# Transformer block with convolution branch, top-k sparse attention and gated feed-forward

A Trainium2 kernel in raw Bass, and a series of changes to it. Each change is traced through the code, then its result is given.

The kernel walks `ORDER`, a list of phases per group of 512 rows: phase A makes the projections, the convolution branch and the top-k search, phase C the attention, merge and residual, and phase F the feed-forward network. Weights stream in chunks through the two slots of `RAW`; the scalar engine makes the high part in `WH`, gpsimd the low part in `WL`, and the tensor engine multiplies with both. In phase C the vector engine and gpsimd build masks in `M`, scores go to PSUM, and exponentials are transposed and split into high and low halves held in `PT` and, for half of the entries, in `WL`. Many views share bytes, so one buffer serves several phases. Each engine runs its own instruction stream, and counted semaphores such as `w_hi`, `w_lo`, `pt_used` and `att_done` order the streams.

## The inputs

The reference program's inputs, by name, type and shape:

~~~text
x: float32 [1, 2048, 1024]
norm_mix: float32 [1, 1024]
w_in: float32 [1, 1024, 4296]
b_gate: float32 [1, 2048]
conv_w: float32 [1, 31, 512]
conv_b: float32 [1, 512]
conv_ln_g: float32 [1, 512]
conv_ln_b: float32 [1, 512]
w_conv_out: float32 [1, 512, 1024]
w_attn_out: float32 [1, 512, 1024]
w_out: float32 [1, 1024, 1024]
norm_ffn: float32 [1, 1024]
w_ffn_gate: float32 [1, 1024, 2816]
w_ffn_up: float32 [1, 1024, 2816]
w_ffn_down: float32 [1, 2816, 1024]
norm_final: float32 [1024]
~~~

## The kernel

This version passes the check below. Parts that the changes do not touch are left out, as marked.

~~~python
import concourse.bass as bass
from concourse import mybir
from concourse.bass import ds
from contextlib import ExitStack
def build_block(nc, A):
    f32, f32r = mybir.dt.float32, mybir.dt.float32r
    i32 = mybir.dt.int32
    ALU, ACT, AX = mybir.AluOpType, mybir.ActivationFunctionType, mybir.AxisListType
    P = 128
    SEQ, D = A["x"].shape[1], A["x"].shape[2]
    CC = A["conv_b"].shape[1]
    TAPS = A["conv_w"].shape[1]
    DFF = A["w_ffn_gate"].shape[2]
    HEADS, DH, TOPK = 8, 64, 256
    RMS_EPS, LN_EPS = 1e-6, 1e-5
    ROWS = 512
    GROUPS = SEQ // ROWS
    RT = ROWS // P
    KD = D // P
    KC = CC // P
    NF = DFF // P
    PARTS = [8, 8, 6]
    assert sum(PARTS) == NF
    ROUNDS = TOPK // 8
    MARK = -3.0e38
    MASKED = -3.0e37
    BIG = 1.0e30
    COL_A, COL_GT = 0, CC
    COL_Q = 2 * CC
    COL_KV = COL_Q + HEADS * DH
    COL_QI = COL_KV + 2 * DH
    COL_KIWI = COL_QI + HEADS * DH
    COL_GA = COL_KIWI + DH + HEADS
    COL_GB = COL_GA + D
    N_CONV, N_Q, N_GATE, N_CO = 2 * KC, 2 * HEADS * DH // P, KD, KC
    A_CONV, A_Q = 0, N_CONV
    A_KV = A_Q + N_Q
    A_KIWI = A_KV + 1
    A_GB = A_KIWI + 1
    A_GA = A_GB + N_GATE
    A_CO = A_GA + N_GATE
    LEN = {"A": A_CO + N_CO, "C": HEADS * DH // P + KD, "F": 3 * NF}
    ORDER = [("A", 0), ("C", 0)]
# ... lines 44 to 46 left out
    BASE, TOTAL = {}, 0
    for ph in ORDER:
        BASE[ph] = TOTAL
        TOTAL += LEN[ph[0]]
        assert LEN[ph[0]] % 2 == 0
    def blocks(g):
        return range(RT * g, RT * g + RT)
    def picks(b):
        return (b + 1) * P > TOPK
    def units(b):
        n = (b + 1) * P
        return [(s, min(512, n - s)) for s in range(0, n, 512)]
    IDX_UNITS = [sum(HEADS * len(units(b)) for b in blocks(g) if picks(b)) for g in range(GROUPS)]
    PICKED = [sum(picks(b) for b in blocks(g)) for g in range(GROUPS)]
# ... lines 61 to 65 left out
    wout_v = A["w_out"][0].rearrange("(k p) n -> p k n", p=P)
    wg_v = A["w_ffn_gate"][0].rearrange("(k p) n -> p k n", p=P)
    wu_v = A["w_ffn_up"][0].rearrange("(k p) n -> p k n", p=P)
    wd_v = A["w_ffn_down"][0].rearrange("(k p) n -> p k n", p=P)
    gb_dram = nc.dram_tensor("gate_b_scratch", (GROUPS, P, KD, ROWS), f32, kind="Internal").ap()
    ma_dram = nc.dram_tensor("conv_branch_scratch", (GROUPS, P, KD, ROWS), f32, kind="Internal").ap()
    x1_dram = nc.dram_tensor("x1_scratch", (GROUPS, P, RT, D), f32, kind="Internal").ap()
    qs_dram = nc.dram_tensor("q_scratch", (GROUPS, P, HEADS, ROWS), f32, kind="Internal").ap()
    ctx = ExitStack()
    with ctx:
        def sb(name, shape, dt):
            return ctx.enter_context(nc.sbuf_tensor(name, shape, dt))
        def region(first, second):
            with nc.sbuf_tensor(*first) as a:
                pass
            return a, sb(*second)
        def sem(name):
            return ctx.enter_context(nc.semaphore(name))
        attn, HT = region(("attn", [P, 2 * KD * ROWS], f32), ("HT", [P, 2, KD, ROWS], f32r))
        GAIN = attn[:, 6 * ROWS:8 * ROWS]
        NY = attn[:, KD * ROWS:2 * KD * ROWS].rearrange("p (t d) -> p t d", t=RT)
        att = attn[:, 0:4 * ROWS].rearrange("p (j n) -> p j n", j=4)
        rsb = attn[:, 4 * ROWS:4 * ROWS + 2 * P].rearrange("p (s n) -> p s n", s=2)
        bcs = attn[:, 4 * ROWS + 2 * P:4 * ROWS + 4 * P].rearrange("p (s n) -> p s n", s=2)
        probs, HF = region(("probs", [P, 4 * SEQ], f32), ("HF", [P, 2, KD, ROWS], f32r))
        XR, QS = region(("XR", [P, RT, D], f32), ("QS", [P, HEADS, ROWS], f32r))
        YS, QI = region(("YS", [P, RT, D], f32), ("QI", [P, HEADS, ROWS], f32r))
        M = QI[:, :, :].rearrange("p (m a) n -> p m (a n)", m=2)
        ATS = QI[:, :, :].rearrange("p (m a) n -> p m a n", m=2)
        KH = sb("KH", [P, SEQ], f32r)
        KL = sb("KL", [P, SEQ], f32r)
        IH = sb("IH", [P, SEQ], f32r)
        IL = sb("IL", [P, SEQ], f32r)
        VV = sb("VV", [P, 2, SEQ // P, DH], f32r)
        WH = sb("WH", [P, 2, 1024], f32r)
        WL = sb("WL", [P, 2, 1024], f32r)
        RAW = sb("RAW", [P, 2, 1024], f32)
        TMP, PT = region(("TMP", [P, 4, 512], f32), ("PT", [P, 2, 2, 512], f32r))
        W = sb("W", [P, KC * (ROWS + TAPS - 1) + KC * ROWS + KD * ROWS], f32)
        XT = W[:, 0:RT * D].rearrange("p (t d) -> p t d", t=RT)
        XN = W[:, RT * D:(RT + 2) * D].rearrange("p (t d) -> p t d", t=2)
        W_USED = (RT + 2) * D
        GW = ROWS + TAPS - 1
        GLU = W[:, 0:KC * GW].rearrange("p (c n) -> p c n", c=KC)
        ACC = W[:, KC * GW:KC * GW + KC * ROWS].rearrange("p (c n) -> p c n", c=KC)
        SGA = W[:, KC * GW + KC * ROWS:].rearrange("p (c n) -> p c n", c=KD)
        SC = W[:, 0:RT * SEQ].rearrange("p (t n) -> p t n", t=RT)
        GB = W[:, 0:KD * ROWS].rearrange("p (c n) -> p c n", c=KD)
        MA = W[:, KD * ROWS:2 * KD * ROWS].rearrange("p (c n) -> p c n", c=KD)
        HIST = sb("HIST", [P, KC, TAPS - 1], f32)
        ident = sb("ident", [P, P], f32)
        identr = sb("identr", [P, P], f32r)
        meanm = sb("meanm", [P, P], f32)
        ones = sb("ones", [P, DH], f32)
        upper = sb("upper", [P, P], f32)
        dist = sb("dist", [P, 512], f32)
# ... lines 122 to 131 left out
        cnt, count, room = sb("cnt", [P, RT, 2], f32), sb("count", [P, RT], f32), sb("room", [P, RT], f32)
        carry = sb("carry", [P, 1], f32)
        part_max = sb("part_max", [P, 2, 4], f32)
        mx = sb("mx", [P, 4, 2], f32)
        den = sb("den", [P, 4, 2, 4], f32)
        rs = sb("rs", [P, 2, 2], f32)
        PS = ctx.enter_context(nc.psum_tensor("PS", [P, 8, 512], f32))
        V_MIX, V_FFN, V_BG, V_CB, V_LG, V_LB = 0, 8, 16, 32, 36, 40
# ... lines 140 to 155 left out
        bit_step = sem("bit_step")
        marked, m0_ready, m_ready, s_psum, max_done, exp_done = sem("keys_marked"), sem("first_mask_ready"), sem("mask_ready"), sem("s_psum"), sem("max_done"), sem("exp_done")
        pt_psum, pt_hi, pt_ready, pt_used = sem("pt_psum"), sem("pt_hi"), sem("pt_ready"), sem("pt_used")
        rsb_ready, pv_psum, bc_done, att_done = sem("rsb_ready"), sem("pv_psum"), sem("bc_copied"), sem("att_done")
        at_hi, at_ready = sem("at_hi"), sem("at_ready")
        gm_in, mg_sum, mg_hi, mg_ready = sem("gates_in"), sem("merged_sum"), sem("merged_hi"), sem("merged_ready")
# ... lines 162 to 165 left out
        def ways(g):
            return (4, 2) if g < 2 else (2, 1)
        def prob(g, i, e):
            held = ways(g)[0]
            n = 2 * SEQ // held
            at = (i % held * 2 + e) * n
            return probs[:, at:at + n]
        def slots(g):
            out, at = [], {}
            for i in range(PAIRS):
                n = RT * g + i // (HEADS // 2) + 1
                mid = min(n, 2 * ((n + 3) // 4))
                for half, (a, z) in enumerate(((0, mid), (mid, n))):
                    at[i, half] = range(len(out), len(out) + (z - a + 1) // 2)
                    out += [(i, k, min(2, z - k)) for k in range(a, z, 2)]
            return out, at
        PAIRS = RT * HEADS // 2
        PT_BASE = [sum(len(slots(a)[0]) for a in range(g)) for g in range(GROUPS)]
        EXP_BASE = [sum(2 * PAIRS * (a + 1) for a in range(g)) for g in range(GROUPS)]
        def pt_end(g, i):
            return PT_BASE[g] + slots(g)[1][i, 1].stop
        def pt_hl(k, part, w):
            s = k % 4
            return PT[:, s, part, 0:w] if s < 2 else WL[:, s - 2, part * 512:part * 512 + w]
        MASK_BASE = [sum((RT - 1) * (a + 1) for a in range(g)) for g in range(GROUPS)]
        def att_j(j):
            return att[:, j, 0:ROWS]
        block = ctx.enter_context(nc.Block())
        @block.sync
        def _(sp):
            def load(c, slot, dst, src):
                if not isinstance(c, int) or c >= 2:
                    sp.wait_ge(w_lo, c - 1)
                sp.dma_start(dst, src).then_inc(w_in_slot[slot], 16)
            def cols(slot, k):
                return RAW[:, slot, :].rearrange("p (k n) -> p k n", k=k)
            def store_rows(g):
                for i, t in enumerate(range(RT - 1, -1, -1)):
                    sp.wait_ge(f_gained, RT * g + i + 1)
                    sp.dma_start(out_v[:, RT * g + t, :], NY[:, t, :]).then_inc(y_out, 16)
            for ph, g in ORDER:
                c0 = BASE[ph, g]
                if ph == "A":
# ... lines 209 to 221 left out
                    with sp.Fori(0, N_CO // 2) as i:
                        for u in range(2):
                            load(c0 + A_CO + u + 2 * i, u, cols(u, KC), wco_v[:, :, ds(2 * P * u + 4 * P * i, 2 * P)])
                elif ph == "C":
                    for q in range(KC):
                        load(c0 + q, q % 2, cols(q % 2, KC), wao_v[:, :, 2 * P * q:2 * P * (q + 1)])
                        if q == 1 and g > 0:
                            store_rows(g - 1)
                    with sp.Fori(0, KD // 2) as i:
                        for u in range(2):
                            load(c0 + KC + u + 2 * i, u, cols(u, 1), wout_v[:, ds(u + 2 * i, 1), :])
                else:
                    f0 = 0
                    for n in PARTS:
# ... lines 236 to 255 left out
        def _(pool):
            steps = [0]
            def chained(ins):
                steps[0] += 1
                ins.then_inc(gstep, 1)
                pool.wait_ge(gstep, steps[0])
            def lo(c, slot):
                pool.wait_ge(w_hi, c + 1)
                nc.gpsimd.tensor_tensor(out=WL[:, slot, :], in0=RAW[:, slot, :], in1=WH[:, slot, :].bitcast(f32),
                                        op=ALU.subtract).then_inc(w_lo, 1)
            def lo_run(c0, n):
                with pool.Fori(0, n // 2) as i:
                    for u in range(2):
                        lo(c0 + u + 2 * i, u)
            chained(nc.gpsimd.memset(ident[:, :], 0.0))
            chained(nc.gpsimd.affine_select(out=ident[:, :], in_=ident[:, :], compare_op=ALU.not_equal, fill=1.0, base=0,
# ... lines 272 to 274 left out
            chained(nc.gpsimd.iota(dist[:, :], pattern=[[1, 512]], base=0, channel_multiplier=-1,
                                   allow_small_or_imprecise_dtypes=True))
            chained(nc.gpsimd.memset(upper[:, :], 0.0))
            nc.gpsimd.affine_select(out=upper[:, :], in_=upper[:, :], compare_op=ALU.is_ge, fill=MASKED, base=0,
                                    pattern=[[-1, P]], channel_multiplier=1).then_inc(consts_pool, 1)
            def hidden(n, base_h, up_to):
                pass
            h_done = 0
            y_done = 0
            for ph, g in ORDER:
                c0 = BASE[ph, g]
                if ph == "A":
                    lo_run(c0, LEN[ph])
                    continue
                if ph == "C":
                    for b in blocks(g)[1:]:
                        for s, w in units(b):
                            t = b % RT
                            pool.wait_ge(marked, MASK_BASE[g] + (t - 1) * (g + 1) + s // 512 + 1)
                            sc = SC[:, t, s:s + w]
                            chained(nc.gpsimd.tensor_scalar(sc, sc, -BIG, float(s - b * P), ALU.mult, ALU.add))
                            if t >= 2:
                                pool.wait_ge(s_psum, EXP_BASE[g] + 2 * (HEADS // 2) * (g + 1) * (t - 1))
                            nc.gpsimd.tensor_tensor(out=M[:, t % 2, s:s + w], in0=sc, in1=dist[:, 0:w], op=ALU.add).then_inc(m_ready, 1)
                    pool.wait_ge(pt_used, pt_end(g, PAIRS - 1))
                    lo_run(c0, LEN[ph])
                    continue
                for n in PARTS:
                    base_h = h_done
                    def product(j):
                        s = j % 2
                        pool.wait_ge(sg_done, base_h + j + 1)
                        pool.wait_ge(up_done, base_h + j + 1)
                        nc.gpsimd.tensor_tensor(out=TMP[:, s, :], in0=TMP[:, s, :], in1=TMP[:, 2 + s, :],
                                                op=ALU.mult).then_inc(h_prod, 1)
                    def h_lo(j):
                        pool.wait_ge(h_hi, base_h + j + 1)
                        nc.gpsimd.tensor_tensor(out=HT[:, 1, j, :], in0=TMP[:, j % 2, :], in1=HT[:, 0, j, :].bitcast(f32),
                                                op=ALU.subtract).then_inc(h_ready, 1)
                    def add_row(i):
                        t, half = RT - 1 - i // 2, i % 2
                        pool.wait_ge(y_copied, y_done // 2 + i // 2 + 1)
                        xr = XR[:, t, 512 * half:512 * half + 512]
                        nc.gpsimd.tensor_tensor(out=xr, in0=xr, in1=YS[:, t, 512 * half:512 * half + 512],
                                                op=ALU.add).then_inc(y_added, 1)
                    last_part = c0 + 3 * n == BASE[ph, g] + LEN["F"]
                    if c0 == BASE[ph, g]:
                        lo(c0, 0)
                        lo(c0 + 1, 1)
                    for j in range(n):
                        lo(c0 + 2 * j + 2, 0)
                        if j >= 1:
                            h_lo(j - 1)
                        lo(c0 + 2 * j + 3, 1)
                        product(j)
                    to_add = 2 * RT if c0 > BASE[ph, g] else 0
                    c0 += 2 * n
                    added = 0
                    for j in range(n):
                        if not (last_part and j >= n - 2):
                            lo(c0 + j + 2, (c0 + j) % 2)
                        if j == 0:
                            h_lo(n - 1)
                            if to_add:
                                pool.wait_ge(x1_in, 16 * (g + 1))
                        else:
                            upto = min(to_add, -(-to_add * j // (n - 2)))
                            while added < upto:
# ... lines 343 to 347 left out
                    c0 += n
                pool.wait_ge(f_ssq, RT * (g + 1))
                ms, y, t, hf = (ssq[:, i, 4:8] for i in range(4))
                chained(nc.gpsimd.tensor_scalar(ms, ssq[:, 3, 0:4], 1.0 / D, RMS_EPS, ALU.mult, ALU.add))
# ... lines 352 to 356 left out
                chained(nc.gpsimd.tensor_tensor(out=y, in0=y, in1=t, op=ALU.mult))
                pool.wait_ge(gain_in, 16 * (g + 1))
                for i, t in enumerate(range(RT - 1, -1, -1)):
                    chained(nc.gpsimd.tensor_scalar(NY[:, t, :], NY[:, t, :], y[:, t:t + 1], None, ALU.mult))
                    nc.gpsimd.tensor_tensor(out=NY[:, t, :], in0=NY[:, t, :], in1=GAIN, op=ALU.mult).then_inc(f_gained, 1)
        @block.scalar
        def _(act):
            def hi(c, slot):
                if isinstance(c, int) and c >= TOTAL:
                    return
                half = (c // 2 if isinstance(c, int) else None)
                act.wait_ge(w_in_slot[slot], hi_wait(c, slot))
                if not isinstance(c, int) or c >= 2:
                    act.wait_ge(w_used, c - 1)
                nc.scalar.activation(WH[:, slot, :], RAW[:, slot, :], ACT.Copy).then_inc(w_hi, 1)
            def hi_wait(c, slot):
                return (c - slot) * 8 + 16
            def used(c):
                act.wait_ge(w_used, c + 1)
# ... lines 376 to 382 left out
            N_CONSTS = 7
            n_step = [0]
            def row_ssq(t, src, dst, done):
                nc.scalar.activation(PS[:, 2 * t:2 * t + 2, :].rearrange("p a n -> p (a n)"), src, ACT.Square, accum_out=dst).then_inc(done, 1)
# ... lines 387 to 401 left out
            def transposed_hi(dst, vec, n):
                act.wait_ge(xn_used, RT * (n + 1))
                if n == 0:
                    act.wait_ge(vec_ready, 1)
                for k in range(KD):
                    nc.scalar.activation(dst[:, 0, k, :], PS[:, k, :], ACT.Copy,
                                         scale=vcol[:, vec + k:vec + k + 1]).then_inc(t_hi, 1)
            for ph, g in ORDER:
                c0 = BASE[ph, g]
                if ph == "A":
# ... lines 412 to 448 left out
                    for j, (dst, c) in enumerate(((KH, c0 + A_KV), (IH, c0 + A_KIWI))):
# ... lines 450 to 453 left out
                        nc.scalar.activation(TMP[:, 2 + j, :], PS[:, 4 + j, :], ACT.Copy,
                                             scale=1.0 if j == 0 else HEADS ** -0.5).then_inc(kv_copied, 1)
                        hi(c + 2, c % 2)
                    for d in range(KD):
# ... lines 458 to 471 left out
                    nc.scalar.activation(VV[:, 0, RT * g:RT * g + RT, :],
                                         PS[:, 4, :].rearrange("p (t d) -> p t d", t=RT)[:, :, DH:2 * DH], ACT.Copy).then_inc(v_hi, 1)
                    for d in range(KD):
                        c = c0 + A_GA + d
# ... lines 476 to 507 left out
                    for b in blocks(g):
                        if not picks(b):
                            continue
                        for h in range(HEADS):
                            for s, w in units(b):
# ... lines 513 to 515 left out
                                nc.scalar.activation(TMP[:, idx_done % 4, 0:w], PS[:, idx_done % 8, 0:w], ACT.Relu,
                                                     scale=DH ** -0.5).then_inc(idx_relu, 1)
                                idx_done += 1
                elif ph == "C":
                    table, at = slots(g)
                    held, lag = ways(g)
                    U = g + 1
                    def bc_copy(k):
                        if k < 0 or k != at[table[k][0], 1].stop - 1:
                            return
                        i = table[k][0]
                        n = PAIRS * g + i
                        act.wait_ge(pv_psum, n + 1)
                        if n >= 2:
                            act.wait_ge(att_done, 2 * (n - 1))
                        nc.scalar.activation(bcs[:, n % 2, :], PS[:, 6 + n % 2, 2 * P:3 * P], ACT.Copy).then_inc(bc_done, 1)
                    for i in range(PAIRS + lag):
                        for e in range(2):
                            banks = at[i - lag, e] if i >= lag else range(0)
                            for u in range(max(U, len(banks))):
                                if u < len(banks):
                                    k = banks[u]
                                    w = table[k][2] * 2 * P
                                    act.wait_ge(pt_psum, PT_BASE[g] + k + 1)
                                    if k >= 4:
                                        act.wait_ge(pt_used, PT_BASE[g] + k - 3)
                                    nc.scalar.activation(pt_hl(k, 0, w), PS[:, 4 + k % 2, 0:w], ACT.Copy).then_inc(pt_hi, 1)
                                    bc_copy(k - 3)
                                if u < U and i < PAIRS:
                                    h = 2 * (i % (HEADS // 2)) + e
                                    s, w = units(RT * g + i // (HEADS // 2))[u]
                                    if u == 0:
                                        act.wait_ge(max_done, 2 * (PAIRS * g + i) + e + 1)
                                        if e == 0 and i >= held:
                                            act.wait_ge(pt_psum, pt_end(g, i - held))
                                            act.wait_ge(rsb_ready, 2 * (PAIRS * g + i - held + 1))
                                    q = U * (2 * i + e) + u
                                    nc.scalar.activation(prob(g, i, e)[:, s:s + w], PS[:, q % 4, 0:w], ACT.Exp,
                                                         bias=mx[:, i % held, e:e + 1], scale=2.0 ** -(h + 1),
                                                         accum_out=den[:, i % held, e, u:u + 1]).then_inc(exp_done, 1)
                    for k in range(len(table) - 3, len(table)):
                        bc_copy(k)
                    pair_done = PAIRS * (g + 1)
                    for j in range(HEADS // 2):
                        if j == 0:
                            act.wait_ge(att_done, 2 * PAIRS * (g + 1))
                        nc.scalar.activation(ATS[:, 0, j, :], att_j(j), ACT.Copy).then_inc(at_hi, 1)
                    act.wait_ge(m_ready, MASK_BASE[g] + (RT - 1) * (g + 1))
                    for s in range(2):
                        act.wait_ge(ma_out[s], 16 * (g + 1) * KD // 2)
                    act.dma_start(GB[:, :, :], gb_dram[g]).then_inc(gm_in, 16)
                    act.dma_start(MA[:, :, :], ma_dram[g]).then_inc(gm_in, 16)
                    act.dma_start(XR[:, :, :], x_v[:, RT * g:RT * g + RT, :]).then_inc(xr_in, 16)
                    for q in range(KC):
                        c = c0 + q
                        used(c)
                        hi(c + 2, c % 2)
                        for e in range(2):
                            d = 2 * q + e
                            act.wait_ge(mg_sum, KD * g + d + 1)
                            nc.scalar.activation(HT[:, 0, d, :], GB[:, d, :], ACT.Copy).then_inc(mg_hi, 1)
                    for q in range(KD):
                        c = c0 + KC + q
                        used(c)
                        hi(c + 2, c % 2)
                    act.wait_ge(x1_done, RT * (g + 1))
                    act.dma_start(x1_dram[g], XR[:, :, :]).then_inc(x1_out, 16)
                    norm_rows(XR, None)
                    transposed_hi(HF, V_FFN, 2 * g + 1)
                else:
                    if g < GROUPS - 1:
                        act.wait_ge(qs_out, 16 * (g + 1))
# ... lines 588 to 592 left out
                    for n in PARTS:
                        base_h = h_done
                        def h_hi_part(j):
                            act.wait_ge(h_prod, base_h + j + 1)
                            nc.scalar.activation(HT[:, 0, j, :], TMP[:, j % 2, :], ACT.Copy).then_inc(h_hi, 1)
                        last_part = c0 + 3 * n == BASE[ph, g] + LEN["F"]
                        for j in range(n):
                            s = j % 2
# ... lines 601 to 619 left out
                        if not last_part:
                            if y_done:
                                act.wait_ge(y_added, 2 * y_done)
                            for i, t in enumerate(range(RT - 1, -1, -1)):
                                if i < RT - 1:
                                    act.wait_ge(y_psum, (RT - 1) * parts + i + 1)
                                else:
                                    used(c0 + n - 1)
                                    hi(c0 + n + 1, 1)
# ... lines 629 to 643 left out
        def _(dve):
            steps = [0]
            def chained(ins):
                steps[0] += 1
                ins.then_inc(dstep, 1)
                dve.wait_ge(dstep, steps[0])
# ... lines 650 to 652 left out
            def rstd_rows():
                nonlocal norms
                dve.wait_ge(ssq_done, RT * (norms + 1))
                ms, y, t = ssq[:, 1, 0:4], ssq[:, 2, 0:4], ssq[:, 3, 4:8]
                if norms == 0 or True:
                    nc.vector.tensor_scalar(ms, ssq[:, 0, 0:4], 1.0 / D, RMS_EPS, ALU.mult, ALU.add).then_inc(sqrt_done, 1)
                dve.wait_ge(sqrt_done, 2 * norms + 2)
                newton(ms, y, t2rows, rstd_done)
                norms += 1
            t2rows = m8[:, 0:4]
            def newton(ms, y, t, done):
                chained(nc.vector.reciprocal(y, y))
                chained(nc.vector.tensor_tensor(out=t, in0=y, in1=y, op=ALU.mult))
                chained(nc.vector.tensor_tensor(out=t, in0=t, in1=ms, op=ALU.mult))
                chained(nc.vector.tensor_scalar(t, t, -0.5, 1.5, ALU.mult, ALU.add))
                nc.vector.tensor_tensor(out=y, in0=y, in1=t, op=ALU.mult).then_inc(done, 1)
            def transposed_lo(dst, vec, n):
                for k in range(KD):
                    dve.wait_ge(t_hi, n * KD + k + 1)
                    nc.vector.scalar_tensor_tensor(out=dst[:, 1, k, :], in0=PS[:, k, :], scalar=vcol[:, vec + k:vec + k + 1],
                                                   in1=dst[:, 0, k, :].bitcast(f32), op0=ALU.mult,
                                                   op1=ALU.subtract).then_inc(t_ready, 1)
            def tap(k):
                nonlocal conv_n
                for c in range(KC):
                    if conv_n >= 1:
                        pass
                    dve.wait_ge(conv_step, KC * conv_n - KC + c + 1)
                    nc.vector.scalar_tensor_tensor(out=ACC[:, c, :], in0=GLU[:, c, k:k + ROWS], scalar=cw[:, c, k:k + 1],
                                                   in1=ACC[:, c, :], op0=ALU.mult, op1=ALU.add).then_inc(conv_step, 1)
                conv_n += 1
            def taps(k0, k1):
                nonlocal conv_n
                with dve.Fori(0, k1 - k0) as i:
                    for c in range(KC):
                        dve.wait_ge(conv_step, KC * conv_n - KC + c + 1 + KC * i)
                        nc.vector.scalar_tensor_tensor(out=ACC[:, c, :], in0=GLU[:, c, ds(k0 + i, ROWS)],
                                                       scalar=cw[:, c, ds(k0 + i, 1)], in1=ACC[:, c, :], op0=ALU.mult,
                                                       op1=ALU.add).then_inc(conv_step, 1)
                conv_n += k1 - k0
# ... lines 693 to 696 left out
            for ph, g in ORDER:
                c0 = BASE[ph, g]
                if ph == "A":
# ... lines 700 to 772 left out
                    for t, b in enumerate(blocks(g)):
                        n = (b + 1) * P
                        if not picks(b):
                            chained(nc.vector.memset(SC[:, t, 0:n], 0.0))
                            chained(nc.vector.tensor_scalar(SC[:, t, n - P:n], upper[:, :], 0.0, None, ALU.is_lt))
                            continue
                        nu = len(units(b))
                        for h in range(HEADS):
                            for u, (s, w) in enumerate(units(b)):
                                dve.wait_ge(idx_relu, idx_done + 1)
                                src = TMP[:, idx_done % 4, 0:w]
                                if h == 0:
                                    nc.vector.tensor_scalar(SC[:, t, s:s + w], src, wi[:, t, h:h + 1], None,
                                                            ALU.mult).then_inc(idx_sum, 1)
                                else:
                                    dve.wait_ge(idx_sum, idx_done - nu + 1)
                                    nc.vector.scalar_tensor_tensor(out=SC[:, t, s:s + w], in0=src, scalar=wi[:, t, h:h + 1],
# ... lines 790 to 795 left out
                    TURNS = sum(-(-(b + 1) * P // 1024) for t, b in chosen) + 6
                    def count_rows(op, step):
                        for t, b in chosen:
                            n = (b + 1) * P
                            for u, s in enumerate(range(0, n, 1024)):
                                w = min(1024, n - s)
                                step(nc.vector.tensor_scalar(flags[:, 0:w], SC[:, t, s:s + w], cand[:, t:t + 1].bitcast(f32), 0.0,
                                                             op, ALU.add, accum_out=cnt[:, t, u:u + 1]))
                        step(nc.vector.tensor_tensor(out=count[:, :], in0=cnt[:, :, 0], in1=cnt[:, :, 1], op=ALU.add))
# ... lines 805 to 808 left out
                    count_rows(ALU.is_ge, chained)
                    chained(nc.vector.tensor_scalar(flip[:, :], count[:, :], float(TOPK), -1.0, ALU.is_lt, ALU.mult))
                    chained(nc.vector.tensor_tensor(out=cand[:, :], in0=bit[:, :], in1=flip[:, :], op=ALU.bitwise_xor))
                    with dve.Fori(0, 31) as i:
                        def turn(ins):
                            ins.then_inc(bit_step, 1)
                            turns[0] += 1
                            dve.wait_ge(bit_step, turns[0] + TURNS * i)
                        before = turns[0]
                        count_rows(ALU.is_ge, turn)
                        turn(nc.vector.scalar_tensor_tensor(out=cand[:, :], in0=count[:, :], scalar=float(TOPK), in1=bit[:, :],
                                                            op0=ALU.is_ge, op1=ALU.mult))
                        turn(nc.vector.tensor_tensor(out=key[:, :], in0=key[:, :], in1=cand[:, :], op=ALU.bitwise_or))
                        turn(nc.vector.tensor_scalar(bit[:, :], bit[:, :], 1, None, ALU.logical_shift_right))
                        turn(nc.vector.tensor_tensor(out=cand[:, :], in0=key[:, :], in1=bit[:, :], op=ALU.bitwise_or))
                        turn(nc.vector.tensor_tensor(out=cand[:, :], in0=cand[:, :], in1=flip[:, :], op=ALU.bitwise_xor))
                        assert turns[0] - before == TURNS
                    turns[0] += 30 * TURNS
                    count_rows(ALU.is_gt, chained)
                    chained(nc.vector.tensor_scalar(room[:, :], count[:, :], -1.0, float(TOPK), ALU.mult, ALU.add))
                elif ph == "C":
                    def mask_unit(t, b, u):
                        s, w = units(b)[u]
                        sc, tie, kth = SC[:, t, s:s + w], ties[:, 0:w], cand[:, t:t + 1].bitcast(f32)
                        if picks(b):
                            chained(nc.vector.tensor_scalar(tie, sc, kth, None, ALU.is_equal))
                            chained(nc.vector.tensor_tensor_scan(tie, tie, tie, carry[:, 0:1] if u else 0.0, ALU.add, ALU.bypass))
                            if u + 1 < len(units(b)):
                                chained(nc.vector.tensor_copy(carry[:, 0:1], tie[:, w - 1:w]))
                            chained(nc.vector.tensor_scalar(tie, tie, room[:, t:t + 1], None, ALU.is_gt))
                            chained(nc.vector.scalar_tensor_tensor(out=tie, in0=sc, scalar=kth, in1=tie, op0=ALU.is_le, op1=ALU.mult))
                            ins = nc.vector.scalar_tensor_tensor(out=sc, in0=sc, scalar=kth, in1=tie, op0=ALU.is_lt, op1=ALU.max)
                            if t > 0:
                                ins.then_inc(marked, 1)
                            else:
                                chained(ins)
                        elif t > 0:
                            nc.vector.memset(carry[:, :], 0.0).then_inc(marked, 1)
                        if t == 0:
                            chained(nc.vector.tensor_scalar(sc, sc, -BIG, float(s - b * P), ALU.mult, ALU.add))
                            nc.vector.tensor_tensor(out=M[:, 0, s:s + w], in0=sc, in1=dist[:, 0:w], op=ALU.add).then_inc(m0_ready, 1)
                    table, at = slots(g)
                    held, lag = ways(g)
                    U = g + 1
                    def weigh(k):
                        if k < 0 or k != at[table[k][0], 1].stop - 1:
                            return
                        i = table[k][0]
                        n = PAIRS * g + i
                        t, j = i // (HEADS // 2), i % (HEADS // 2)
                        dve.wait_ge(bc_done, n + 1)
                        for e in range(2):
                            nc.vector.tensor_tensor(out=att[DH * e:DH * e + DH, j, t * P:(t + 1) * P],
                                                    in0=PS[0:DH, 6 + n % 2, e * P:(e + 1) * P], in1=bcs[DH * e:DH * e + DH, n % 2, :],
                                                    op=ALU.mult).then_inc(att_done, 1)
                    for u in range(U):
                        mask_unit(0, RT * g, u)
                    for i in range(PAIRS + lag):
                        for e in range(2):
                            if i < PAIRS:
                                b, h = RT * g + i // (HEADS // 2), 2 * (i % (HEADS // 2)) + e
                                top = mx[:, i % held, e:e + 1]
                                if i >= held:
                                    dve.wait_ge(exp_done, EXP_BASE[g] + 2 * U * (i - held + 1))
                                for u, (s, w) in enumerate(units(b)):
                                    q = U * (2 * i + e) + u
                                    dve.wait_ge(s_psum, EXP_BASE[g] + q + 1)
                                    ins = nc.vector.tensor_reduce(part_max[:, e, u:u + 1] if U > 1 else top, PS[:, q % 4, 0:w],
                                                                  op=ALU.max, axis=AX.X)
                                chained(ins)
                                if U > 1:
                                    chained(nc.vector.tensor_reduce(top, part_max[:, e, 0:U], op=ALU.max, axis=AX.X))
                                nc.vector.tensor_scalar(top, top, -2.0 ** -(h + 1), None, ALU.mult).then_inc(max_done, 1)
                            if i >= lag:
# ... lines 883 to 888 left out
                                if e == 0:
                                    n = PAIRS * g + i - lag
                                    sums = den[:, (i - lag) % held, :, 0:U]
                                    dve.wait_ge(exp_done, EXP_BASE[g] + 2 * U * (i - lag + 1))
# ... lines 893 to 896 left out
                                    for f in range(2):
                                        nc.vector.tensor_scalar(rsb[:, n % 2, DH * f:DH * f + DH], ones[:, :], rs[:, n % 2, f:f + 1],
                                                                None, ALU.mult).then_inc(rsb_ready, 1)
                        if i < PAIRS and i // (HEADS // 2) + 1 < RT and i % (HEADS // 2) < U:
                            t = i // (HEADS // 2) + 1
                            mask_unit(t, RT * g + t, i % (HEADS // 2))
# ... lines 903 to 920 left out
                    dve.wait_ge(xr_in, 16 * (g + 1))
                    dve.wait_ge(w_used, c0 + LEN["C"])
                    for t in range(RT):
                        nc.vector.tensor_tensor(out=XR[:, t, :], in0=PS[:, 2 * t:2 * t + 2, :].rearrange("p a n -> p (a n)"),
# ... lines 925 to 927 left out
                else:
                    dve.wait_ge(y_added, 2 * RT * (len(PARTS) - 1) * (g + 1))
                    for i, t in enumerate(range(RT - 1, -1, -1)):
                        if i == 0:
                            dve.wait_ge(y_psum, (RT - 1) * (len(PARTS) * (g + 1) - 1) + 1)
                        else:
                            dve.wait_ge(w_used, c0 + LEN["F"])
                        nc.vector.tensor_tensor(out=NY[:, t, :], in0=PS[:, 2 * t:2 * t + 2, :].rearrange("p a n -> p (a n)"),
                                                in1=XR[:, t, :], op=ALU.add).then_inc(ny_done, 1)
        @block.tensor
        def _(pe):
            mm = nc.tensor.matmul
            def rows_t(n):
                for t in range(RT):
                    pe.wait_ge(xn_ready, RT * n + t + 1)
                    for k in range(KD):
                        ins = nc.tensor.transpose(PS[:, k, t * P:(t + 1) * P], XN[:, t % 2, k * P:(k + 1) * P], ident[:, :])
                    ins.then_inc(xn_used, 1)
            def col_chunk(c, slot, bank, src, ready=None, ready_at=0):
                pe.wait_ge(w_lo, c + 1)
                for k in range(KD):
                    if ready is not None:
                        pe.wait_ge(ready, ready_at + k + 1)
                    wh, wl = WH[:, slot, k * P:(k + 1) * P], WL[:, slot, k * P:(k + 1) * P]
                    mm(PS[:, bank, :], wh, src[:, 0, k, :], start=k == 0, stop=False)
                    mm(PS[:, bank, :], wh, src[:, 1, k, :], start=False, stop=False)
                    ins = mm(PS[:, bank, :], wl, src[:, 0, k, :], start=False, stop=k == KD - 1)
                ins.then_inc(w_used, 1)
            def half_chunk(c, slot, banks, src, ready=None, ready_at=0):
                pe.wait_ge(w_lo, c + 1)
                for e in range(2):
                    for k in range(KC):
                        if ready is not None:
                            pe.wait_ge(ready, ready_at + k + 1)
                        at = slice(k * 2 * P + e * P, k * 2 * P + (e + 1) * P)
                        o = PS[:, banks[e], :]
                        mm(o, WH[:, slot, at], src(0, k), start=k == 0, stop=False)
                        mm(o, WH[:, slot, at], src(1, k), start=False, stop=False)
                        ins = mm(o, WL[:, slot, at], src(0, k), start=False, stop=k == KC - 1)
                ins.then_inc(w_used, 1)
# ... lines 968 to 989 left out
            for ph, g in ORDER:
# ... lines 991 to 1051 left out
                elif ph == "C":
# ... lines 1053 to 1061 left out
                    U = g + 1
                    def transposes(k):
                        i, k0, tiles = table[k]
                        pe.wait_ge(exp_done, EXP_BASE[g] + 2 * U * (i + 1))
                        if PT_BASE[g] + k >= 2:
                            pe.wait_ge(pt_ready, PT_BASE[g] + k - 1)
                        for a in range(tiles):
                            for e in range(2):
                                ins = nc.tensor.transpose(PS[:, 4 + k % 2, (2 * a + e) * P:(2 * a + e + 1) * P],
                                                          prob(g, i, e)[:, (k0 + a) * P:(k0 + a + 1) * P], ident[:, :])
                        ins.then_inc(pt_psum, 1)
                    def values(k):
# ... lines 1074 to 1077 left out
                        if k0 == 0 and n >= 2:
                            pe.wait_ge(att_done, 2 * (n - 1))
                        pe.wait_ge(pt_ready, PT_BASE[g] + k + 1)
                        o = PS[0:DH, 6 + n % 2, 0:2 * P]
                        end = RT * g + i // (HEADS // 2)
                        for a in range(tiles):
# ... lines 1084 to 1087 left out
                            ins = mm(o, vl, p_hi, start=False, stop=k0 + a == end)
                        ins.then_inc(pt_used, 1)
                        if k0 + tiles == end + 1:
                            pe.wait_ge(rsb_ready, 2 * n + 2)
# ... lines 1092 to 1151 left out
_INS = ["x", "norm_mix", "w_in", "b_gate", "conv_w", "conv_b", "conv_ln_g", "conv_ln_b", "w_conv_out", "w_attn_out",
        "w_out", "norm_ffn", "w_ffn_gate", "w_ffn_up", "w_ffn_down", "norm_final"]
def kernel(**inputs):
# ... lines 1155 to 1159 left out
    for name in _INS:
        a = np.ascontiguousarray(inputs[name])
        arrays[f"in_{name}"] = a
        aps[name] = nc.dram_tensor(f"in_{name}", a.shape, mybir.dt.from_np(a.dtype), kind="ExternalInput").ap()
    aps["out"] = nc.dram_tensor("out_0", arrays["in_x"].shape, mybir.dt.float32, kind="ExternalOutput").ap()
# ... lines 1165 to 1168 left out
~~~

## The check

Each version is built for the chip and then run in the instruction-level simulator with its race detector on. The run must end, and the outputs must be finite and agree with the reference within bounds. A version can fail by a data race (a PSUM bank conflict among them), a semaphore race, a deadlock, NaN or inf, wrong values, a read of memory that it has not written, or a refusal by the build. The simulator fills memory that was never written with NaN and refuses most reads of bytes that still belong to an earlier tile.

## Change 1, to the kernel above

~~~diff
--- before.py
+++ after.py
@@ -296,8 +296,11 @@
                             if t >= 2:
                                 pool.wait_ge(s_psum, EXP_BASE[g] + 2 * (HEADS // 2) * (g + 1) * (t - 1))
                             nc.gpsimd.tensor_tensor(out=M[:, t % 2, s:s + w], in0=sc, in1=dist[:, 0:w], op=ALU.add).then_inc(m_ready, 1)
+                    pool.wait_ge(pt_used, pt_end(g, PAIRS - 1) - 3)
+                    lo(c0, 0)
                     pool.wait_ge(pt_used, pt_end(g, PAIRS - 1))
-                    lo_run(c0, LEN[ph])
+                    lo(c0 + 1, 1)
+                    lo_run(c0 + 2, LEN[ph] - 2)
                     continue
                 for n in PARTS:
                     base_h = h_done
~~~

In phase C the gpsimd engine now forms the low part of the first weight chunk once all but the last three `pt_used` counts have arrived, and the rest after the last. Two things are to be checked: whether none of the last three entries of `slots(g)` uses `WL[:, 0, :]` through `pt_hl` in any group, and whether `w_hi` and `w_lo` still pair each chunk with its slot.

`PAIRS` is 16, four pairs for each of four blocks. In group 0 `slots(g)` gives a pair 1, 1, 2 and 2 entries as `n` runs from 1 to 4, so the table holds 4 * 6 = 24 entries and `pt_end(0, 15)` is 24. `pt_hl` places an entry with `k % 4 == 2` in `WL[:, 0, :]`, high half in columns 0 to 511 and low half from 512. The last three entries are 21, 22 and 23, and 22 % 4 is 2.

`values` raises `pt_used` once per entry, so the new wait for 21 covers entries 0 to 20 only. Entry 22's high half, which the scalar copy behind `pt_hi` writes, must stay readable until the low half is formed for `pt_ready` and `values(22)` has run. `lo(c0, 0)` overwrites all 1024 columns of that slot; its other wait, on `w_hi`, counts weight chunks.

The pairing itself holds: `c0` is even, chunks are taken in order with slot `c % 2`, and each adds one to `w_lo`. The write to `WL` races with the reads of entry 22.

Verdict: it fails with a data race.

Result: the version failed with a data race.

~~~text
RaceCondition: Single-core race (core 0)
WRITE(WL) without proper synchronization with prior op READ(WL) which is DVE instruction #664, but this WRITE is only synchronized with DVE instructions through #658.
Prior Instruction I-9388 : DVE TensorTensor wait:S[pt_hi]>=23 out=[dt.float32r@WL_set+512:[[2048, 128], [1, 512]]] in=[dt.float32@PS_set+2048:[[4096, 128], [1, 512]], dt.float32@WL_set:[[2048, 128], [1, 512]]] op=AluOpType.subtract  update:S[pt_ready]++1
Current Instruction I-1343 :  PL TensorTensor wait:S[w_hi]>=39 out=[dt.float32r@WL_set:[[2048, 128], [1, 1024]]] in=[dt.float32@RAW_set:[[2048, 128], [1, 1024]], dt.float32@WH_set:[[2048, 128], [1, 1024]]] op=AluOpType.subtract  update:S[w_lo]++1
~~~

## Change 2, to the kernel above

~~~diff
--- before.py
+++ after.py
@@ -557,8 +557,7 @@
                         bc_copy(k)
                     pair_done = PAIRS * (g + 1)
                     for j in range(HEADS // 2):
-                        if j == 0:
-                            act.wait_ge(att_done, 2 * PAIRS * (g + 1))
+                        act.wait_ge(att_done, 2 * (PAIRS * (g + 1) - HEADS // 2 + j + 1))
                         nc.scalar.activation(ATS[:, 0, j, :], att_j(j), ACT.Copy).then_inc(at_hi, 1)
                     act.wait_ge(m_ready, MASK_BASE[g] + (RT - 1) * (g + 1))
                     for s in range(2):
~~~

The scalar engine's single wait on `att_done` before the copies into `ATS` becomes one wait per `j`, each with its own threshold. Two things are to be checked: whether each threshold on `att_done` covers every write that `weigh` makes to `att[:, j, 0:ROWS]`, and whether all reads of the `M` bytes under `ATS[:, 0, j, :]` are finished when that copy starts.

`weigh` takes pair `i` with `j = i % (HEADS // 2)` and raises `att_done` once for each of its two writes. With 16 pairs and `HEADS // 2` equal to 4, `att[:, j, 0:ROWS]` is written by pairs j, 4 + j, 8 + j and 12 + j. Pairs go in order, as the `2 * (n - 1)` waits for banks `6 + n % 2` require, and VectorE's queue is strict FIFO by the Trainium skill's PSUM page. After pair 12 + j the count is 2 * (16g + 13 + j), exactly the new threshold; for `j` = 3 it is 32(g + 1).

`ATS[:, 0, j, :]` is `QI[:, j, :]`, columns 512j to 512j + 511 of `M[:, 0, :]`. The score matmuls read `M`: gpsimd waits on `s_psum` before refilling a slot. Ahead of these copies the scalar stream has waited for `max_done` of pair 15, `e` = 1. The vector engine raises that count only after waiting for `s_psum` up to `EXP_BASE[g] + 32 * U`, every score unit of the group. All reads of `M` are therefore finished before the copy for `j` = 0.

Verdict: it passes the check.

Result: the version passed the check.

## Change 3, to the kernel above

This one passes the check and is taken as given; later changes start from it.

~~~diff
--- before.py
+++ after.py
@@ -558,7 +558,7 @@
                     pair_done = PAIRS * (g + 1)
                     for j in range(HEADS // 2):
                         if j == 0:
-                            act.wait_ge(att_done, 2 * PAIRS * (g + 1))
+                            act.wait_ge(att_done, 2 * pair_done)
                         nc.scalar.activation(ATS[:, 0, j, :], att_j(j), ACT.Copy).then_inc(at_hi, 1)
                     act.wait_ge(m_ready, MASK_BASE[g] + (RT - 1) * (g + 1))
                     for s in range(2):
~~~

## Change 4, on top of change 3

~~~diff
--- before.py
+++ after.py
@@ -837,13 +837,9 @@
                                 chained(nc.vector.tensor_copy(carry[:, 0:1], tie[:, w - 1:w]))
                             chained(nc.vector.tensor_scalar(tie, tie, room[:, t:t + 1], None, ALU.is_gt))
                             chained(nc.vector.scalar_tensor_tensor(out=tie, in0=sc, scalar=kth, in1=tie, op0=ALU.is_le, op1=ALU.mult))
-                            ins = nc.vector.scalar_tensor_tensor(out=sc, in0=sc, scalar=kth, in1=tie, op0=ALU.is_lt, op1=ALU.max)
-                            if t > 0:
-                                ins.then_inc(marked, 1)
-                            else:
-                                chained(ins)
-                        elif t > 0:
-                            nc.vector.memset(carry[:, :], 0.0).then_inc(marked, 1)
+                            chained(nc.vector.scalar_tensor_tensor(out=sc, in0=sc, scalar=kth, in1=tie, op0=ALU.is_lt, op1=ALU.max))
+                        if t > 0:
+                            nc.vector.tensor_copy(carry[:, 0:1], carry[:, 0:1]).then_inc(marked, 1)
                         if t == 0:
                             chained(nc.vector.tensor_scalar(sc, sc, -BIG, float(s - b * P), ALU.mult, ALU.add))
                             nc.vector.tensor_tensor(out=M[:, 0, s:s + w], in0=sc, in1=dist[:, 0:w], op=ALU.add).then_inc(m0_ready, 1)
~~~

In `mask_unit` the final mask operation is now always chained, and for `t > 0` a copy of `carry` onto itself raises `marked` in every block. Two things are to be checked: whether `carry` has been written before each such copy reads it, including where `picks(b)` is false, and whether later accesses to `carry` are ordered after that copy, which signals only `marked`.

In the version it starts from, `mask_unit` writes `carry` in two lines: the memset under `elif t > 0`, which the diff removes, and `tensor_copy(carry[:, 0:1], tie[:, w - 1:w])`, which needs `picks(b)` and `u + 1 < len(units(b))`. Group 0 runs first. Its blocks span 128 to 512 columns, so `units(b)` has one entry and the surviving writer is never emitted there. `mask_unit(0, 0, 0)` leaves `carry` alone. At `i` = 0 the loop calls `mask_unit(1, 1, 0)`; `picks(1)` asks 256 > 256 and is false, so the new copy reads `carry` with no write before it.

Ordering after the copy is sound. Every later access lies in a picking block, behind a `chained` `is_equal` whose `dstep` count is awaited.

On a chip, stale bytes copied onto themselves would do no harm, since the scan reads `carry` only for `u > 0`, after the preceding unit wrote it. The simulator's rule on unwritten memory is what breaks.

Verdict: it reads memory that it has not written, or goes out of bounds.

Result: the version read memory that it had not written, or went out of bounds.

~~~text
RuntimeError: Attempt to read data for sbuf tensor carry (id: 46) accessed memory that's uninitialized
~~~
